# Attention phase: half-array score matmuls on unpadded Q and rope-key tiles, and evacuation of the AV accumulators split over VectorE and ScalarE with a delayed finalize

A Trainium2 kernel in raw Bass for eight cores, reviewed for correctness before it was run.

## The reference

~~~python
import math
import jax, jax.numpy as jnp
from jax import lax
import numpy as np
D_MODEL = 2048
BATCH = 16
SEQ = 2048
DEPTH = 4
CTX_LEN = 256
GRID_W = 64
QBLK = 128
ROPE_BASE = 10000.0
EPS = 1e-6
DIFF_HEADS = 8
DIFF_HD = 64
DIFF_VD = 2 * DIFF_HD
DIFF_W = DIFF_HEADS * DIFF_VD
DIFF_SCALE = DIFF_HD ** -0.5
MLA_HEADS = 8
MLA_Q_RANK = 512
MLA_KV_RANK = 256
MLA_NOPE = 128
MLA_ROPE = 64
MLA_VD = 128
MLA_W = MLA_HEADS * MLA_VD
MLA_SCALE = (MLA_NOPE + MLA_ROPE) ** -0.5
ROPE_DIM = 64
AXIS_DIM = ROPE_DIM // 2
D_FF = 4 * D_MODEL
N_BRANCH = 2
N_MOD = 6
IN_SPLITS = (
    DIFF_HEADS * 2 * DIFF_HD,
    DIFF_HEADS * 2 * DIFF_HD,
    DIFF_HEADS * DIFF_VD,
    MLA_Q_RANK,
    MLA_KV_RANK,
    MLA_ROPE,
    N_BRANCH * D_MODEL,
)
IN_W = sum(IN_SPLITS)
kernel_name = "hybrid_diffattn_mla_dit_trunk"
def rmsnorm(x, g):
    xf = x.astype(jnp.float32)
    y = xf * lax.rsqrt(jnp.mean(xf * xf, axis=-1, keepdims=True) + EPS)
    return (y * g.astype(jnp.float32)).astype(x.dtype)
def modulate(h, shift, scale):
    return h * (1 + scale) + shift
def axial_tables(n_tokens):
    rows = n_tokens // GRID_W
    row, col = jnp.meshgrid(jnp.arange(rows), jnp.arange(GRID_W), indexing="ij")
    row = row.reshape(-1).astype(jnp.float32)
    col = col.reshape(-1).astype(jnp.float32)
    freqs = ROPE_BASE ** (-jnp.arange(0, AXIS_DIM, 2, dtype=jnp.float32) / AXIS_DIM)
    ang_r = row[:, None] * freqs
    ang_c = col[:, None] * freqs
    ang = jnp.concatenate([ang_r, ang_r, ang_c, ang_c], axis=-1)
    return jnp.cos(ang), jnp.sin(ang)
def rotate_half_axial(x):
    h = AXIS_DIM // 2
    return jnp.concatenate([-x[..., h:AXIS_DIM], x[..., :h],
                            -x[..., AXIS_DIM + h:], x[..., AXIS_DIM:AXIS_DIM + h]], axis=-1)
def apply_rope(x, rope):
    cos, sin = rope
    xf = x.astype(jnp.float32)
    out = xf * cos[None, :, None, :] + rotate_half_axial(xf) * sin[None, :, None, :]
    return out.astype(x.dtype)
def sweep_query_blocks(fn, qs):
    b, t = qs[0].shape[:2]
    nb = t // QBLK
    blocks = tuple(jnp.moveaxis(q.reshape(b, nb, QBLK, *q.shape[2:]), 1, 0) for q in qs)
    out = lax.map(lambda blk: fn(*blk), blocks)
    out = jnp.moveaxis(out, 0, 1)
    return out.reshape(b, t, *out.shape[3:])
def diff_block(q1, q2, k1, k2, v, lam):
    s1 = jnp.einsum("bqhd,bkhd->bhqk", q1, k1).astype(jnp.float32) * DIFF_SCALE
    s2 = jnp.einsum("bqhd,bkhd->bhqk", q2, k2).astype(jnp.float32) * DIFF_SCALE
    a = jax.nn.softmax(s1, axis=-1) - lam * jax.nn.softmax(s2, axis=-1)
    return jnp.einsum("bhqk,bkhd->bqhd", a.astype(v.dtype), v)
def mla_block(q, k, v):
    s = jnp.einsum("bqhd,bkhd->bhqk", q, k).astype(jnp.float32) * MLA_SCALE
    p = jax.nn.softmax(s, axis=-1)
    return jnp.einsum("bhqk,bkhd->bqhd", p.astype(v.dtype), v)
def mixer_projections(h, w_in, b_gate, q_a_norm, w_uq, kv_a_norm, w_ukv, rope):
    b, t, _ = h.shape
    offsets = [int(o) for o in np.cumsum(IN_SPLITS)[:-1]]
    qd, kd, vd, cq, ckv, kr, gpre = jnp.split(h @ w_in, offsets, axis=-1)
    qd = qd.reshape(b, t, DIFF_HEADS, 2, DIFF_HD)
    kd = kd.reshape(b, t, DIFF_HEADS, 2, DIFF_HD)
    q1, q2 = qd[..., 0, :], qd[..., 1, :]
    k1, k2 = kd[..., 0, :], kd[..., 1, :]
    v_d = vd.reshape(b, t, DIFF_HEADS, DIFF_VD)
    qm = (rmsnorm(cq, q_a_norm) @ w_uq).reshape(b, t, MLA_HEADS, MLA_NOPE + MLA_ROPE)
    q_nope, q_pe = qm[..., :MLA_NOPE], qm[..., MLA_NOPE:]
    kv = (rmsnorm(ckv, kv_a_norm) @ w_ukv).reshape(b, t, MLA_HEADS, MLA_NOPE + MLA_VD)
    k_nope, v_m = kv[..., :MLA_NOPE], kv[..., MLA_NOPE:]
    k_pe = kr.reshape(b, t, 1, MLA_ROPE)
    if rope is not None:
        q1, q2, k1, k2 = (apply_rope(a, rope) for a in (q1, q2, k1, k2))
        q_pe = apply_rope(q_pe, rope)
        k_pe = apply_rope(k_pe, rope)
    q_m = jnp.concatenate([q_nope, q_pe], axis=-1)
    k_m = jnp.concatenate([k_nope, jnp.broadcast_to(k_pe, (b, t, MLA_HEADS, MLA_ROPE))], axis=-1)
    gates = jax.nn.sigmoid((gpre + b_gate).astype(jnp.float32)).astype(h.dtype)
    return (q1, q2, q_m), (k1, k2, v_d, k_m, v_m), gates
def mix(queries, keys, gates, lam, lam_init, diff_subln, w_o_diff, w_o_mla, w_out):
    q1, q2, q_m = queries
    k1, k2, v_d, k_m, v_m = keys
    b, t = q1.shape[:2]
    y_d = sweep_query_blocks(lambda a, c: diff_block(a, c, k1, k2, v_d, lam), (q1, q2))
    y_d = rmsnorm(y_d, diff_subln) * (1.0 - lam_init)
    y_m = sweep_query_blocks(lambda a: mla_block(a, k_m, v_m), (q_m,))
    y_d = y_d.reshape(b, t, DIFF_W) @ w_o_diff
    y_m = y_m.reshape(b, t, MLA_W) @ w_o_mla
    merged = gates[..., :D_MODEL] * y_d + gates[..., D_MODEL:] * y_m
    return merged @ w_out
def sq_relu_mlp(h, w1, w2):
    u = jax.nn.relu(h @ w1)
    return (u * u) @ w2
def setup_inputs(seed: int = 0) -> dict:
    key = jax.random.key(seed)
    ks = jax.random.split(key, 24)
    def nrm(k, shape, scale):
        return jax.random.normal(k, shape, jnp.float32) * scale
    def gain(k, shape):
        return 1.0 + 0.02 * jax.random.normal(k, shape, jnp.float32)
    L, D = DEPTH, D_MODEL
    return {
        "x": nrm(ks[0], (BATCH, SEQ, D), 1.0),
        "c": nrm(ks[1], (BATCH, D), 1.0),
        "ctx": nrm(ks[2], (BATCH, CTX_LEN, D), 1.0),
        "c_ctx": nrm(ks[3], (D,), 0.5),
        "w_ada": nrm(ks[4], (L, D, N_MOD * D), 0.5 * D ** -0.5),
        "b_ada": nrm(ks[5], (L, N_MOD * D), 0.01),
        "norm1_g": gain(ks[6], (L, D)),
        "norm2_g": gain(ks[7], (L, D)),
        "w_in": nrm(ks[8], (L, D, IN_W), D ** -0.5),
        "b_gate": nrm(ks[9], (L, N_BRANCH * D), 0.01),
        "q_a_norm": gain(ks[10], (L, MLA_Q_RANK)),
        "w_uq": nrm(ks[11], (L, MLA_Q_RANK, MLA_HEADS * (MLA_NOPE + MLA_ROPE)), MLA_Q_RANK ** -0.5),
        "kv_a_norm": gain(ks[12], (L, MLA_KV_RANK)),
        "w_ukv": nrm(ks[13], (L, MLA_KV_RANK, MLA_HEADS * (MLA_NOPE + MLA_VD)), MLA_KV_RANK ** -0.5),
        "diff_lambda": nrm(ks[14], (L, 4, DIFF_HD), 0.1),
        "diff_subln": gain(ks[15], (L, DIFF_VD)),
        "w_o_diff": nrm(ks[16], (L, DIFF_W, D), DIFF_W ** -0.5),
        "w_o_mla": nrm(ks[17], (L, MLA_W, D), MLA_W ** -0.5),
        "w_out": nrm(ks[18], (L, D, D), D ** -0.5),
        "w_mlp1": nrm(ks[19], (L, D, D_FF), D ** -0.5),
        "w_mlp2": nrm(ks[20], (L, D_FF, D), D_FF ** -0.5),
        "final_norm_g": gain(ks[21], (D,)),
    }
def reference(x, c, ctx, c_ctx, w_ada, b_ada, norm1_g, norm2_g, w_in, b_gate, q_a_norm, w_uq,
              kv_a_norm, w_ukv, diff_lambda, diff_subln, w_o_diff, w_o_mla, w_out, w_mlp1,
              w_mlp2, final_norm_g):
    seq = x.shape[1]
    rope = axial_tables(seq)
    xc = ctx
    silu_c = jax.nn.silu(c)
    silu_cc = jax.nn.silu(c_ctx)
    for l in range(DEPTH):
        mod_x = (silu_c @ w_ada[l] + b_ada[l])[:, None, :]
        mod_c = silu_cc @ w_ada[l] + b_ada[l]
        sh1, sc1, g1, sh2, sc2, g2 = jnp.split(mod_x, N_MOD, axis=-1)
        csh1, csc1, cg1, csh2, csc2, cg2 = jnp.split(mod_c, N_MOD, axis=-1)
        lam_init = 0.8 - 0.6 * math.exp(-0.3 * l)
        dl = diff_lambda[l].astype(jnp.float32)
        lam = jnp.exp(jnp.sum(dl[0] * dl[1])) - jnp.exp(jnp.sum(dl[2] * dl[3])) + lam_init
        proj_w = (w_in[l], b_gate[l], q_a_norm[l], w_uq[l], kv_a_norm[l], w_ukv[l])
        mix_w = (lam, lam_init, diff_subln[l], w_o_diff[l], w_o_mla[l], w_out[l])
        hx = modulate(rmsnorm(x, norm1_g[l]), sh1, sc1)
        hc = modulate(rmsnorm(xc, norm1_g[l]), csh1, csc1)
        qx, kx, gx = mixer_projections(hx, *proj_w, rope)
        qc, kc, gc = mixer_projections(hc, *proj_w, None)
        keys_lat = tuple(jnp.concatenate([a, b], axis=1) for a, b in zip(kc, kx))
        x = x + g1 * mix(qx, keys_lat, gx, *mix_w)
        x = x + g2 * sq_relu_mlp(modulate(rmsnorm(x, norm2_g[l]), sh2, sc2), w_mlp1[l], w_mlp2[l])
        if l < DEPTH - 1:
            xc = xc + cg1 * mix(qc, kc, gc, *mix_w)
            xc = xc + cg2 * sq_relu_mlp(modulate(rmsnorm(xc, norm2_g[l]), csh2, csc2),
                                        w_mlp1[l], w_mlp2[l])
    return rmsnorm(x, final_norm_g)
~~~

## The kernel before

This version passed the check below.

Parts that the change does not touch are left out, as marked.

~~~python
import math
from contextlib import ExitStack
import numpy as np
import concourse.bass as bass
import concourse.mybir as mybir
from concourse.bass_utils import run_bass_kernel_spmd
F32 = mybir.dt.float32
BF16 = mybir.dt.bfloat16
AF = mybir.ActivationFunctionType
ALU = mybir.AluOpType
AX = mybir.AxisListType
NCORES = 8
D = 2048
DEPTH = 4
SEQ = 2048
CTX = 256
NB = 2
NTOK = NB * (SEQ + CTX)
LAT0 = NB * CTX
EPS = 1e-6
DIFF_SCALE = 64 ** -0.5
MLA_SCALE = 192 ** -0.5
DFF = 8192
NH = 8
WB = 256
LKV = SEQ + CTX
VW = 129
TILES = [(0, 512, 2, True)] + [(LAT0 + i * 1024, 1024, i // 2, False) for i in range(4)]
# ... lines 29 to 40 left out
class Sched:
    def __init__(self, nc, es, n_sp=44, n_pool=44):
# ... lines 43 to 47 left out
        for n in ("pe", "act", "dve", "pool"):
            self.sem[n] = es.enter_context(nc.semaphore("s_" + n))
# ... lines 50 to 54 left out
        for q, n in (("sp", n_sp), ("pool", n_pool)):
            for i in range(n):
                idx = len(self.dsem)
                self.dsem.append(es.enter_context(nc.semaphore(f"d_{q}{i}")))
# ... lines 59 to 62 left out
        self.ninstr = 0
    def buf(self, name):
        return Buf(self, name)
    def _wait(self, eng, clock, val):
# ... lines 67 to 74 left out
        self.ninstr += 1
    def _deps(self, eng, reads, writes, is_dma):
        need = {}
        for b in reads:
# ... lines 79 to 88 left out
        for k, v in need.items():
            if k == "pe" and eng == "pe":
                continue
            self._wait(eng, k, v)
    def op(self, eng, reads, writes, fn, signal=True):
        self._deps(eng, reads, writes, False)
        ins = fn(self.engs[eng])
# ... lines 96 to 105 left out
        return ins
    def dma(self, q, out_ap, in_ap, reads=(), writes=(), join=False):
        sl = self.qsems[q]
        i = sl[self.qnext[q]]
# ... lines 110 to 137 left out
class Stream:
    def __init__(self, name, src, k0, KC, chunks):
        self.name = name
        self.src = src
# ... lines 142 to 151 left out
def make_streams():
    S = {}
# ... lines 154 to 174 left out
WSHAPES = {
# ... lines 176 to 178 left out
A_SRCS = ("w_in", "w_uq", "w_ukv")
V_N1, V_N2, V_BG, V_QA, V_KVA, V_BADA = 0, 16, 32, 64, 68, 70
V_PER_LAYER = 70 + 96
V_FINAL = DEPTH * V_PER_LAYER
NVEC = V_FINAL + 16
ADA_UNITS = 96
class Builder:
# ... lines 186 to 220 left out
    def build(self):
        nc = self.nc
        with ExitStack() as es:
# ... lines 224 to 227 left out
            for i in range(2):
                pair = es.enter_context(nc.psum_tensor(f"pp{i}", [128, 1024], F32))
                self.psS.append((pair, S.buf(f"pp{i}")))
                self.ps += [pair[:, 0:512], pair[:, 512:1024]]
            for i in range(4, 8):
                self.ps.append(es.enter_context(nc.psum_tensor(f"ps{i}", [128, 512], F32))[:, :])
# ... lines 234 to 282 left out
    def T(self, es, name, shape, dtype):
        self.uid += 1
        name = f"{name}_u{self.uid}"
        t = es.enter_context(self.nc.sbuf_tensor(name, shape, dtype))
# ... lines 287 to 289 left out
    def consts(self, es):
        S = self.S
# ... lines 292 to 320 left out
    def conv_gen(self, l, group):
        S = self.S
        PIECE = 2048
# ... lines 324 to 329 left out
        for (src, k0, KC), slist in by_src.items():
# ... lines 331 to 355 left out
            W = self.wsrc[src]
# ... lines 357 to 385 left out
    def ada_gen(self, l, bank):
        S = self.S
# ... lines 388 to 476 left out
    def gemm_F(self, idxs, stream, blks, nchunks, rhs_fn, rhs_bufs, nsub, bank_groups, epilogue, between=None):
        S = self.S
        KC = stream.KC
# ... lines 480 to 503 left out
    def rstd_from_stats(self, banks, nsub, dim, rstd, rstd_b):
        S = self.S
# ... lines 506 to 512 left out
    def alloc_A(self, sc):
        T = self.T
        S = self.S
# ... lines 516 to 534 left out
        self.pools = {"xc": self.xc, "tmpf": self.tmpf, "stage": self.stage, "sq": self.sq, "xb": self.xb, "vst": self.vst}
    def rot(self, name):
        lst = self.pools[name]
        i = self.rr[name]
        self.rr[name] = (i + 1) % len(lst)
        return lst[i]
    def norm_modulate(self, load_chunk, nsub, A, Bsh, j, out_t, out_b, stat_banks):
        S = self.S
        Tw = nsub * 512
        for c in range(16):
# ... lines 545 to 547 left out
            for s in range(nsub):
                bk = stat_banks[s]
                S.op("pe", [sq_b, self.ones_b], [self.psb[bk]],
                     lambda e: e.matmul(self.ps[bk][:, :], self.ones[:, :], sq[:, s * 512:(s + 1) * 512],
                                        start=(c == 0), stop=(c == 15)))
        self.rstd_from_stats(stat_banks, nsub, D, self.rstd, self.rstd_b)
        for c in range(16):
            xt, xb_ = load_chunk(c)
            tf, tf_b = self.rot("tmpf")
            S.op("dve", [xb_, self.rstd_b, A[1]], [tf_b],
                 lambda e: e.scalar_tensor_tensor(out=tf[:, 0:Tw], in0=xt[:, 0:Tw], scalar=A[0][:, j, c:c + 1],
                                                  in1=self.rstd[:, 0:Tw], op0=ALU.mult, op1=ALU.mult))
            S.op("act", [tf_b, self.mod_b], [out_b],
                 lambda e: e.activation(out=out_t[:, c, 0:Tw], in_=tf[:, 0:Tw], func=AF.Identity,
                                        bias=self.mod[:, j, Bsh + c:Bsh + c + 1], scale=1.0))
    def store_pieces(self, dst2d, st, st_b, t):
        for c0, w, d0 in y_pieces(t):
            self.S.dma("pool", dst2d[:, d0:d0 + w], st[:, c0:c0 + w], reads=[st_b])
    def epi_copy_store(self, banks, nsub, dst2d, t):
        S = self.S
        st, st_b = self.rot("stage")
        for s in range(nsub):
            bk = banks[s]
            S.op("act", [self.psb[bk]], [st_b],
                 lambda e: e.activation(out=st[:, s * 512:(s + 1) * 512], in_=self.ps[bk][:, :], func=AF.Copy))
        self.store_pieces(dst2d, st, st_b, t)
    def epi_rope_store(self, banks, nsub, pos0, dst2d, t):
        S = self.S
        xb, xb_b = self.rot("xb")
        for s in range(nsub):
            bk = banks[s]
            S.op("act", [self.psb[bk]], [xb_b],
                 lambda e: e.activation(out=xb[:, s * 512:(s + 1) * 512], in_=self.ps[bk][:, :], func=AF.Copy))
        def post():
            st, st_b = self.rot("stage")
            for s in range(nsub):
                bk = banks[s]
                rb = 6 + s
                S.op("pe", [xb_b, self.rT_b], [self.psb[rb]],
                     lambda e: e.matmul(self.ps[rb][:, :], self.rT[:, :], xb[:, s * 512:(s + 1) * 512],
                                        start=True, stop=True))
                t1, t1_b = self.rot("tmpf")
                t2, t2_b = self.rot("tmpf")
                p = pos0 + s * 512
                S.op("act", [self.psb[bk]], [t1_b],
                     lambda e: e.activation(out=t1[:, 0:512], in_=self.ps[bk][:, :], func=AF.Copy))
                S.op("act", [self.psb[rb]], [t2_b],
                     lambda e: e.activation(out=t2[:, 0:512], in_=self.ps[rb][:, :], func=AF.Copy))
                S.op("dve", [t1_b, self.cs_b], [t1_b],
                     lambda e: e.tensor_tensor(out=t1[:, 0:512], in0=t1[:, 0:512], in1=self.cs[:, p:p + 512], op=ALU.mult))
# ... lines 598 to 604 left out
    def phase_A(self, l, t):
        S = self.S
        tok0, Tw, j, is_ctx = TILES[t]
        nsub = Tw // 512
        src = self.xin if l == 0 else self.XS
        vb = l * V_PER_LAYER
        pos0 = 0 if is_ctx else (tok0 - LAT0) % SEQ
        st = self.streams
        cols = slice(tok0, tok0 + Tw)
        def load_chunk(c):
            xt, xb_ = self.rot("xc")
            S.dma("sp", xt[:, 0:Tw], src[c * 128:(c + 1) * 128, tok0:tok0 + Tw], writes=[xb_])
            return xt, xb_
        plan = []
        p_win = []
        p_ada = {}
        for b in range(st["win_f"].nblk):
            p_win.append(len(plan))
            plan.append((st["win_f"], b))
            if self.ada is not None and self.ada_next < ADA_UNITS and b >= 3:
                p_ada[b] = len(plan)
                plan.append(("ada", l + 1, self.ada_next))
                self.ada_next += 1
        p_wint = len(plan)
# ... lines 629 to 641 left out
        def epi_win(ci, banks):
            if ci < 6:
                if ci < 4:
                    dst_t, dst_b, cc, first, lastc = self.cq32, self.cq32_b, ci, ci == 0, ci == 3
                else:
                    dst_t, dst_b, cc, first, lastc = self.ckv32, self.ckv32_b, ci - 4, ci == 4, ci == 5
                sq, sq_b = self.rot("sq")
                for s in range(nsub):
                    bk = banks[s]
                    S.op("act", [self.psb[bk]], [dst_b],
                         lambda e: e.activation(out=dst_t[:, cc, s * 512:(s + 1) * 512], in_=self.ps[bk][:, :], func=AF.Copy))
                    S.op("act", [self.psb[bk]], [sq_b],
                         lambda e: e.activation(out=sq[:, s * 512:(s + 1) * 512], in_=self.ps[bk][:, :], func=AF.Square))
                def post():
                    for s in range(nsub):
                        rb = 6 + s
                        S.op("pe", [sq_b, self.ones_b], [self.psb[rb]],
                             lambda e: e.matmul(self.ps[rb][:, :], self.ones[:, :], sq[:, s * 512:(s + 1) * 512],
                                                start=first, stop=lastc))
                    if lastc:
                        if ci == 3:
                            n_t, n_b, nn, dim, gv = self.cqn, self.cqn_b, 4, 512, V_QA
                        else:
                            n_t, n_b, nn, dim, gv = self.ckvn, self.ckvn_b, 2, 256, V_KVA
                        self.rstd_from_stats([6, 7], nsub, dim, self.rstd, self.rstd_b)
# ... lines 667 to 672 left out
            if ci < 23:
                if ci < 14:
                    dst = self.QD[ci - 6]
                elif ci < 22:
                    dst = self.KD[ci - 14]
                else:
                    dst = self.KMP
                if is_ctx:
                    self.epi_copy_store(banks, nsub, dst, t)
                    return None
                return self.epi_rope_store(banks, nsub, pos0, dst, t)
            g = ci - 23
            sg, sg_b = self.rot("stage")
            for s in range(nsub):
                bk = banks[s]
                S.op("act", [self.psb[bk], self.vec_b], [sg_b],
                     lambda e: e.activation(out=sg[:, s * 512:(s + 1) * 512], in_=self.ps[bk][:, :], func=AF.Sigmoid,
                                            bias=self.vec[:, vb + V_BG + g:vb + V_BG + g + 1], scale=1.0))
            S.dma("pool", self.G[g, :, cols], sg[:, 0:Tw], reads=[sg_b])
            return None
        def between(bi):
            if bi in p_ada:
                self.ada_step(p_ada[bi])
            if bi % 2 == 1:
                self.bg_step(2 if not is_ctx else 1)
        self.gemm_F(p_win, st["win_f"], list(range(st["win_f"].nblk)), 55, rhs_h, [self.hT_b], nsub, groups, epi_win, between)
        self.gemm_T(p_wint, st["win_t"], self.hT, self.hT_b, 16, Tw, self.VD, t)
# ... lines 700 to 718 left out
    def gemm_T(self, plan_base, stream, act_t, act_b, KC, Tw, dstV, t):
        S = self.S
        slots = [self.wq_get(plan_base + b, oldest=plan_base) for b in range(4)]
        pairs = [[0, 1], [2, 3]]
        for tb in range(Tw // 128):
            banks = pairs[tb % 2]
            for cb in range(4):
                wt, wb_ = slots[cb]
                bk = banks[cb // 2]
                half = (cb % 2) * 256
                for kc in range(KC):
                    S.op("pe", [wb_, act_b], [self.psb[bk]],
                         lambda e: e.matmul(self.ps[bk][:, half:half + 256], act_t[:, kc, tb * 128:(tb + 1) * 128],
                                            wt[:, kc * WB:(kc + 1) * WB], start=(kc == 0), stop=(kc == KC - 1)),
                             signal=(kc == KC - 1))
            sv, sv_b = self.rot("vst")
            for hb in range(2):
                bk = banks[hb]
                S.op("act", [self.psb[bk]], [sv_b],
                     lambda e: e.activation(out=sv[:, hb * 4:(hb + 1) * 4, 0:128],
                                            in_=self.ps[bk][:, :].rearrange("p (h c) -> p h c", h=4), func=AF.Copy))
            for c0, w, d0 in y_pieces(t):
                if c0 <= tb * 128 < c0 + w:
                    r0 = d0 + tb * 128 - c0
                    S.dma("pool", dstV[r0:r0 + 128, :], sv[:, :, :].rearrange("p h c -> p (h c)"), reads=[sv_b])
    def alloc_B(self, sc, l):
        T = self.T
        S = self.S
        self.sets = []
        for i in range(2):
            u = {}
            u["dK"] = [T(sc, f"dK{i}{h}", [128, LKV], BF16) for h in range(2)]
            u["dQ"] = [[T(sc, f"dQ{i}{h}{c}", [128, LKV], BF16) for c in range(2)] for h in range(2)]
            u["dV"] = T(sc, f"dV{i}", [128, 18, 2 * VW], BF16)
            u["mK"] = [T(sc, f"mK{i}{h}", [128, LKV], BF16) for h in range(2)]
            u["mQ"] = [T(sc, f"mQ{i}{h}", [128, LKV], BF16) for h in range(2)]
            u["mQP"] = T(sc, f"mQP{i}", [128, LKV], BF16)
            u["mV"] = T(sc, f"mV{i}", [128, 18, 2 * VW], BF16)
            self.sets.append(u)
        self.KP = [[T(sc, f"KP{b}{c}", [128, LKV], BF16) for c in range(2)] for b in range(NB)]
        self.E = [T(sc, f"E{i}", [128, 1024], BF16) for i in range(4)]
        self.acc = [T(sc, f"acc{i}", [128, 8, VW], F32) for i in range(2)]
        self.den = [T(sc, f"den{i}", [128, 8], F32) for i in range(2)]
        self.ssq = [T(sc, f"ssq{i}", [128, 4], F32) for i in range(2)]
        self.yf = [T(sc, f"yf{i}", [128, 4, 128], F32) for i in range(2)]
        self.yq = [T(sc, f"yq{i}", [128, 4, 128], F32) for i in range(2)]
        self.yb = [T(sc, f"yb{i}", [128, 8, 128], BF16) for i in range(3)]
        self.ys = [T(sc, f"ys{i}", [128, 1024], BF16) for i in range(3)]
        self.sub, self.sub_b = T(sc, "sub", [128, 128], F32)
        self.pools = {"E": self.E, "acc": self.acc, "den": self.den, "ssq": self.ssq, "yf": self.yf, "yq": self.yq,
                      "yb": self.yb, "ys": self.ys}
        self.rr = {k: 0 for k in self.pools}
        lam_init = 0.8 - 0.6 * math.exp(-0.3 * l)
        S.dma("sp", self.sub[:], self.subln[:, l * 128:(l + 1) * 128], writes=[self.sub_b])
        S.op("dve", [self.sub_b], [self.sub_b],
             lambda e: e.tensor_scalar(out=self.sub[:], in0=self.sub[:], scalar1=1.0 - lam_init, scalar2=None, op0=ALU.mult))
        for i in range(2):
            for h in range(2):
                for c in range(2):
                    t, b = self.sets[i]["dQ"][h][c]
                    r0 = 64 * (1 - c)
                    S.op("dve", [], [b], lambda e: e.memset(t[r0:r0 + 64, :], 0.0))
                t, b = self.KP[i][h]
                r0 = 64 * (1 - h)
                S.op("dve", [], [b], lambda e: e.memset(t[r0:r0 + 64, :], 0.0))
    def load_unit(self, u):
        S = self.S
        b, p = u // 4, u % 4
        st = self.sets[u % 2]
        cols = slice(b * LKV, (b + 1) * LKV)
        for hh in range(2):
            h = 2 * p + hh
            t, tb = st["dK"][hh]
            S.dma("sp", t[:, :], self.KD[h, :, cols], writes=[tb])
            for c in range(2):
                t, tb = st["dQ"][hh][c]
                S.dma("sp", t[64 * c:64 * c + 64, :], self.QD[h, 64 * c:64 * c + 64, cols], writes=[tb])
        t, tb = st["dV"]
        S.dma("sp", t[:, :, :], self.VD[cols, 2 * p * VW:(2 * p + 2) * VW].rearrange("(j p) c -> p j c", p=128), writes=[tb])
        for hh in range(2):
            h = 2 * p + hh
            t, tb = st["mK"][hh]
            S.dma("sp", t[:, :], self.KMN[h, :, cols], writes=[tb])
            t, tb = st["mQ"][hh]
            S.dma("sp", t[:, :], self.QMN[h, :, cols], writes=[tb])
        t, tb = st["mQP"]
        S.dma("sp", t[:, :], self.QMP[p, :, cols], writes=[tb])
        t, tb = st["mV"]
        S.dma("sp", t[:, :, :], self.VM[cols, 2 * p * VW:(2 * p + 2) * VW].rearrange("(j p) c -> p j c", p=128), writes=[tb])
        if p == 0:
            for c in range(2):
                t, tb = self.KP[b][c]
                S.dma("sp", t[64 * c:64 * c + 64, :], self.KMP[64 * c:64 * c + 64, cols], writes=[tb])
    def phase_B(self, l, last):
        S = self.S
        NU = NB * NH // 2
        steps = []
        for u in range(NU):
            p = u % 4
            qg = [(CTX + g * 512, 512, list(range(18))) for g in range(4)]
            if not last:
                qg.append((0, CTX, [0, 1]))
            for kind in (0, 1, 2):
                for (q0, qw, kbs) in qg:
                    g = {"u": u, "kind": kind, "q0": q0, "qw": qw, "n": len(kbs)}
                    for i, kb in enumerate(kbs):
                        steps.append((g, i, kb))
        n = len(steps)
        psS = [self.psS[0], self.psS[1]]
        ES = {}
        def smm(s):
            g, i, kb = steps[s]
            st = self.sets[g["u"] % 2]
            qw, q0 = g["qw"], g["q0"]
            pt, pb = psS[s % 2]
            ks = slice(kb * 128, (kb + 1) * 128)
            for c in range(2):
                out = pt[:, c * 512:c * 512 + qw]
                if g["kind"] < 2:
                    K, K_b = st["dK"][g["kind"]]
                    Q, Q_b = st["dQ"][g["kind"]][c]
                    S.op("pe", [K_b, Q_b], [pb], lambda e: e.matmul(out, K[:, ks], Q[:, q0:q0 + qw], start=True, stop=True),
                         signal=(c == 1))
                else:
                    K, K_b = st["mK"][c]
                    Q, Q_b = st["mQ"][c]
                    QP, QP_b = st["mQP"]
                    KP, KP_b = self.KP[g["u"] // 4][c]
                    S.op("pe", [K_b, Q_b], [pb], lambda e: e.matmul(out, K[:, ks], Q[:, q0:q0 + qw], start=True, stop=False), signal=False)
                    S.op("pe", [KP_b, QP_b], [pb], lambda e: e.matmul(out, KP[:, ks], QP[:, q0:q0 + qw], start=False, stop=True),
                         signal=(c == 1))
        def xp(s):
            g, i, kb = steps[s]
            qw = g["qw"]
            pt, pb = psS[s % 2]
            e1, e1_b = self.rot("E")
            src = pt[:, :].rearrange("p (c q) -> p c q", c=2)[:, :, 0:qw]
            dst = e1[:, 0:2 * qw].rearrange("p (c q) -> p c q", c=2)
            S.op("act", [pb], [e1_b],
                 lambda e: e.activation(out=dst, in_=src, func=AF.Exp, scale=DIFF_SCALE if g["kind"] < 2 else MLA_SCALE))
            ES[s] = (e1, e1_b)
        def av(s):
            g, i, kb = steps[s]
            st = self.sets[g["u"] % 2]
            qw = g["qw"]
            e1, e1_b = ES.pop(s)
            V, V_b = st["dV"] if g["kind"] < 2 else st["mV"]
            for slot in range(2 * (qw // 128)):
                qb, c = slot // 2, slot % 2
                hh = g["kind"] if g["kind"] < 2 else c
                bk, pos = 4 + slot // 3, slot % 3
                S.op("pe", [e1_b, V_b], [self.psb[bk]],
                     lambda e: e.matmul(self.ps[bk][:, pos * VW:(pos + 1) * VW], e1[:, c * qw + qb * 128:c * qw + (qb + 1) * 128],
                                        V[:, kb, hh * VW:(hh + 1) * VW], start=(i == 0 and pos == 0), stop=(i == g["n"] - 1),
                                        skip_group_check=True),
                     signal=(slot == 2 * (qw // 128) - 1))
        def finalize(g):
            qw = g["qw"]
            nq = qw // 128
            ns = 2 * nq
            acc, acc_b = self.rot("acc")
            den, den_b = self.rot("den")
            for k in range((ns + 2) // 3):
                w = min(3, ns - 3 * k)
                S.op("dve", [self.psb[4 + k]], [acc_b],
                     lambda e: e.tensor_copy(acc[:, 3 * k:3 * k + w, :],
                                             self.ps[4 + k][:, 0:w * VW].rearrange("p (s c) -> p s c", s=w)))
            S.op("dve", [acc_b], [den_b], lambda e: e.reciprocal(out=den[:, 0:ns], in_=acc[:, 0:ns, 128]))
            yb, yb_b = self.rot("yb")
            if g["kind"] < 2:
                d2 = den[:, 0:ns].rearrange("p (q c) -> p q c", c=2)
                S.op("dve", [den_b, self.lamt_b], [den_b],
                     lambda e: e.tensor_scalar(out=d2[:, :, 1], in0=d2[:, :, 1], scalar1=self.lamt[:, 0:1], scalar2=None, op0=ALU.mult))
                S.op("dve", [acc_b, den_b], [acc_b],
                     lambda e: e.tensor_tensor(out=acc[:, 0:ns, 0:128], in0=acc[:, 0:ns, 0:128],
                                               in1=den[:, 0:ns].unsqueeze(2).to_broadcast([128, ns, 128]), op=ALU.mult))
                yf, yf_b = self.rot("yf")
                yq, yq_b = self.rot("yq")
                ssq, ssq_b = self.rot("ssq")
                a4 = acc[:, 0:ns, 0:128].rearrange("p (q c) d -> p q c d", c=2)
                S.op("dve", [acc_b], [yf_b],
                     lambda e: e.tensor_tensor(out=yf[:, 0:nq, :], in0=a4[:, :, 0, :], in1=a4[:, :, 1, :], op=ALU.add))
                S.op("dve", [yf_b], [yq_b],
                     lambda e: e.tensor_tensor(out=yq[:, 0:nq, :], in0=yf[:, 0:nq, :], in1=yf[:, 0:nq, :], op=ALU.mult))
                S.op("dve", [yq_b], [ssq_b], lambda e: e.reduce_sum(out=ssq[:, 0:nq], in_=yq[:, 0:nq, :], axis=AX.X))
                return yb, yb_b, (yf, yf_b, yq, yq_b, ssq, ssq_b)
            else:
                S.op("dve", [acc_b, den_b], [yb_b],
                     lambda e: e.tensor_tensor(out=yb[:, 0:ns, :], in0=acc[:, 0:ns, 0:128],
                                               in1=den[:, 0:ns].unsqueeze(2).to_broadcast([128, ns, 128]), op=ALU.mult))
            return yb, yb_b, None
        def head_norm(g, yb, yb_b, rest):
            nq = g["qw"] // 128
            yf, yf_b, yq, yq_b, ssq, ssq_b = rest
            S.op("act", [ssq_b, self.epst_b], [ssq_b],
                 lambda e: e.activation(out=ssq[:, 0:nq], in_=ssq[:, 0:nq], func=AF.Ln, bias=self.epst[:, 0:1], scale=1.0 / 128))
            S.op("act", [ssq_b], [ssq_b],
                 lambda e: e.activation(out=ssq[:, 0:nq], in_=ssq[:, 0:nq], func=AF.Exp, scale=-0.5))
            S.op("dve", [yf_b, ssq_b], [yq_b],
                 lambda e: e.tensor_tensor(out=yq[:, 0:nq, :], in0=yf[:, 0:nq, :],
                                           in1=ssq[:, 0:nq].unsqueeze(2).to_broadcast([128, nq, 128]), op=ALU.mult))
            S.op("dve", [yq_b, self.sub_b], [yb_b],
                 lambda e: e.tensor_tensor(out=yb[:, 0:nq, :], in0=yq[:, 0:nq, :],
                                           in1=self.sub[:, :].unsqueeze(1).to_broadcast([128, nq, 128]), op=ALU.mult))
        def flip(g, yb, yb_b):
            qw = g["qw"]
            nq = qw // 128
            b, p = g["u"] // 4, g["u"] % 4
            diff = g["kind"] < 2
            blocks = [(0, qb, qb) for qb in range(nq)] if diff else [(c, qb, qb * 2 + c) for c in range(2) for qb in range(nq)]
            pt = self.ps[7][:, :].bitcast(BF16)
            for c, qb, i in blocks:
                S.op("pe", [yb_b, self.ident_b], [self.psb[7]],
                     lambda e: e.transpose(pt[:, c * qw + qb * 128:c * qw + (qb + 1) * 128], yb[:, i, :], self.ident[:, :]),
                     signal=((c, qb, i) == blocks[-1]))
            w = qw if diff else 2 * qw
            ys, ys_b = self.rot("ys")
            S.op("dve", [self.psb[7]], [ys_b], lambda e: e.tensor_copy(ys[:, 0:w], pt[:, 0:w]))
            c0 = b * LKV + g["q0"]
            if diff:
                S.dma("pool", self.YD[2 * p + g["kind"], :, c0:c0 + qw], ys[:, 0:qw], reads=[ys_b])
            else:
                for c in range(2):
                    S.dma("pool", self.YM[2 * p + c, :, c0:c0 + qw], ys[:, c * qw:(c + 1) * qw], reads=[ys_b])
        self.load_unit(0)
        self.load_unit(1)
        due = []
        norms = []
        smm(0)
        smm(1)
        nload = 2
        for s in range(n):
            xp(s)
            if s + 2 < n:
                smm(s + 2)
            av(s)
            while norms and norms[0][0] <= s:
                _, args = norms.pop(0)
                head_norm(*args)
            while due and due[0][0] <= s:
                _, g, yb, yb_b = due.pop(0)
                flip(g, yb, yb_b)
            g, i, kb = steps[s]
            if i == g["n"] - 1:
                yb, yb_b, rest = finalize(g)
                if rest is not None:
                    norms.append((s + 5, (g, yb, yb_b, rest)))
                due.append((s + 11, g, yb, yb_b))
                self.bg_step(2)
                if s + 1 == n or steps[s + 1][0]["u"] != g["u"]:
                    if nload < NU:
                        self.load_unit(nload)
                        nload += 1
        for _, args in norms:
            head_norm(*args)
        for _, g, yb, yb_b in due:
            flip(g, yb, yb_b)
    def alloc_C(self, sc):
        T = self.T
        self.alloc_wslots(sc, 4)
        self.xt, _ = T(sc, "xt", [128, 16, 1024], F32)
        self.xt_b = [self.S.buf(f"xt{c}") for c in range(16)]
        self.mh, self.mh_b = T(sc, "mh", [128, 16, 1024], BF16)
        self.r1, self.r1_b = T(sc, "r1", [128, 16, 1024], BF16)
        self.rstd, self.rstd_b = T(sc, "rstdc", [128, 1024], F32)
        self.tmpf = [T(sc, f"tmpfc{i}", [128, 1024], F32) for i in range(3)]
        self.sq = [T(sc, f"sqc{i}", [128, 1024], BF16) for i in range(2)]
        self.gb = [T(sc, f"gb{i}", [128, 1024], BF16) for i in range(4)]
        self.rr = {"tmpf": 0, "sq": 0, "gb": 0}
        self.pools = {"tmpf": self.tmpf, "sq": self.sq, "gb": self.gb}
    def phase_C(self, l, t, last):
        S = self.S
        tok0, Tw, j, is_ctx = TILES[t]
        nsub = Tw // 512
        src = self.xin if l == 0 else self.XS
        st = self.streams
        cols = slice(tok0, tok0 + Tw)
        ps, psb = self.ps, self.psb
        plan = []
        for bi in range(8):
            plan.append((st["wod_f"], bi))
            plan.append((st["wom_f"], bi))
        p_wout = len(plan)
        plan += [(st["wout_f"], bi) for bi in range(8)]
# ... lines 1003 to 1008 left out
        for h in range(2 * NH):
            Y = self.YD[h] if h < NH else self.YM[h - NH]
            for pi, (c0, w, d0) in enumerate(y_pieces(t)):
                S.dma("sp", self.r1[:, h, c0:c0 + w], Y[:, d0:d0 + w], writes=[self.r1_b], join=(h > 0 or pi > 0))
        for c in range(16):
            S.dma("sp", self.xt[:, c, 0:Tw], src[c * 128:(c + 1) * 128, cols], writes=[self.xt_b[c]])
        groups = [[0, 1, 2, 3], [4, 5, 6, 7]]
        gi = 0
        for bi in range(8):
            wd, wd_b = self.wq_get(2 * bi, oldest=2 * bi)
            wm, wm_b = self.wq_get(2 * bi + 1, oldest=2 * bi)
            for jj in range(2):
                c = bi * 2 + jj
                banks = groups[gi % 2]
                gi += 1
                gd, gd_b = self.rot("gb")
                gm, gm_b = self.rot("gb")
                S.dma("sp", gd[:, 0:Tw], self.G[c, :, cols], writes=[gd_b])
                S.dma("sp", gm[:, 0:Tw], self.G[16 + c, :, cols], writes=[gm_b])
                for s in range(nsub):
                    for (wt, wb_, off, bk) in ((wd, wd_b, 0, banks[s]), (wm, wm_b, 8, banks[2 + s])):
                        for kc in range(8):
                            S.op("pe", [wb_, self.r1_b], [psb[bk]],
                                 lambda e: e.matmul(ps[bk][:, :], wt[:, kc * WB + jj * 128:kc * WB + (jj + 1) * 128],
                                                    self.r1[:, off + kc, s * 512:(s + 1) * 512], start=(kc == 0), stop=(kc == 7)),
                                 signal=(kc == 7))
                for s in range(nsub):
                    t1, t1_b = self.rot("tmpf")
                    t2, t2_b = self.rot("tmpf")
                    sl = slice(s * 512, (s + 1) * 512)
                    S.op("act", [psb[banks[s]]], [t1_b],
                         lambda e: e.activation(out=t1[:, 0:512], in_=ps[banks[s]][:, :], func=AF.Copy))
                    S.op("act", [psb[banks[2 + s]]], [t2_b],
                         lambda e: e.activation(out=t2[:, 0:512], in_=ps[banks[2 + s]][:, :], func=AF.Copy))
                    S.op("dve", [t1_b, gd_b], [t1_b],
                         lambda e: e.tensor_tensor(out=t1[:, 0:512], in0=t1[:, 0:512], in1=gd[:, sl], op=ALU.mult))
# ... lines 1045 to 1051 left out
        def epi_wout(ci, banks):
            for s in range(nsub):
                bk = banks[s]
                sl = slice(s * 512, (s + 1) * 512)
                tf, tf_b = self.rot("tmpf")
                S.op("act", [psb[bk], self.mod_b], [tf_b],
                     lambda e: e.activation(out=tf[:, 0:512], in_=ps[bk][:, :], func=AF.Copy,
                                            scale=self.mod[:, j, 32 + ci:33 + ci]))
                S.op("dve", [tf_b, self.xt_b[ci]], [self.xt_b[ci]],
# ... lines 1061 to 1068 left out
        for q in range(4):
            def epi_w1(ci, banks):
                for s in range(nsub):
                    bk = banks[s]
                    sl = slice(s * 512, (s + 1) * 512)
                    tf, tf_b = self.rot("tmpf")
                    S.op("act", [psb[bk]], [tf_b], lambda e: e.activation(out=tf[:, 0:512], in_=ps[bk][:, :], func=AF.Relu))
                    S.op("dve", [tf_b], [self.r1_b],
                         lambda e: e.tensor_tensor(out=self.r1[:, ci, sl], in0=tf[:, 0:512], in1=tf[:, 0:512], op=ALU.mult))
                return None
            def epi_w2(ci, banks):
                for s in range(nsub):
                    bk = banks[s]
                    sl = slice(s * 512, (s + 1) * 512)
                    tf, tf_b = self.rot("tmpf")
                    S.op("act", [psb[bk], self.mod_b], [tf_b],
                         lambda e: e.activation(out=tf[:, 0:512], in_=ps[bk][:, :], func=AF.Copy,
                                                scale=self.mod[:, j, 80 + ci:81 + ci]))
                    S.op("dve", [tf_b, self.xt_b[ci]], [self.xt_b[ci]],
# ... lines 1088 to 1092 left out
        self.wq_done()
        if not last:
            for c in range(16):
                S.dma("pool", self.XS[c * 128:(c + 1) * 128, cols], self.xt[:, c, 0:Tw], reads=[self.xt_b[c]])
        else:
            for c in range(16):
                sq, sq_b = self.rot("sq")
                S.op("act", [self.xt_b[c]], [sq_b], lambda e: e.activation(out=sq[:, 0:Tw], in_=self.xt[:, c, 0:Tw], func=AF.Square))
                for s in range(nsub):
                    bk = 6 + s
                    S.op("pe", [sq_b, self.ones_b], [psb[bk]],
                         lambda e: e.matmul(ps[bk][:, :], self.ones[:, :], sq[:, s * 512:(s + 1) * 512], start=(c == 0), stop=(c == 15)))
            self.rstd_from_stats([6, 7], nsub, D, self.rstd, self.rstd_b)
            o0 = tok0 - LAT0
            for c in range(16):
                tf, tf_b = self.rot("tmpf")
                S.op("dve", [self.xt_b[c], self.rstd_b, self.vec_b], [tf_b],
                     lambda e: e.scalar_tensor_tensor(out=tf[:, 0:Tw], in0=self.xt[:, c, 0:Tw],
                                                      scalar=self.vec[:, V_FINAL + c:V_FINAL + c + 1],
                                                      in1=self.rstd[:, 0:Tw], op0=ALU.mult, op1=ALU.mult))
                S.dma("pool", self.yout[c * 128:(c + 1) * 128, o0:o0 + Tw], tf[:, 0:Tw], reads=[tf_b])
def fm(v, nch):
    return np.ascontiguousarray(np.asarray(v, np.float32).reshape(nch, 128).T)
# ... lines 1116 to 1132 left out
def rot_matrix_T():
    R = np.zeros((64, 64), np.float32)
    for i in range(64):
        blk, o = divmod(i, 32)
        if o < 16:
            R[i, blk * 32 + o + 16] = -1.0
        else:
            R[i, blk * 32 + o - 16] = 1.0
    R128 = np.zeros((128, 128), np.float32)
# ... lines 1142 to 1186 left out
_CACHE = {}
# ... lines 1188 to 1205 left out
~~~

## The change

The attention phase stops padding queries and rope keys with zero rows. One 128-row tile holds both 64-row halves, and each half is contracted by its own matmul on rows `64*c` to `64*c + 64`, so the two can use different row groups of the PE array. At the end of a query group VectorE drains all but the last AV bank at once, while ScalarE drains the last one after the next step's exp. The rest of the finalize moves into the next step, so the exp stream is held up less. With the merged tiles, SBUF use shrinks.

~~~diff
--- before.py
+++ after.py
@@ -747,18 +747,21 @@
         self.sets = []
         for i in range(2):
             u = {}
             u["dK"] = [T(sc, f"dK{i}{h}", [128, LKV], BF16) for h in range(2)]
-            u["dQ"] = [[T(sc, f"dQ{i}{h}{c}", [128, LKV], BF16) for c in range(2)] for h in range(2)]
+            u["dQ"] = [T(sc, f"dQ{i}{h}", [128, LKV], BF16) for h in range(2)]
             u["dV"] = T(sc, f"dV{i}", [128, 18, 2 * VW], BF16)
             u["mK"] = [T(sc, f"mK{i}{h}", [128, LKV], BF16) for h in range(2)]
             u["mQ"] = [T(sc, f"mQ{i}{h}", [128, LKV], BF16) for h in range(2)]
             u["mQP"] = T(sc, f"mQP{i}", [128, LKV], BF16)
             u["mV"] = T(sc, f"mV{i}", [128, 18, 2 * VW], BF16)
             self.sets.append(u)
-        self.KP = [[T(sc, f"KP{b}{c}", [128, LKV], BF16) for c in range(2)] for b in range(NB)]
+        self.KP = [T(sc, f"KP{b}", [128, LKV], BF16) for b in range(NB)]
         self.E = [T(sc, f"E{i}", [128, 1024], BF16) for i in range(4)]
-        self.acc = [T(sc, f"acc{i}", [128, 8, VW], F32) for i in range(2)]
+        self.acc = []
+        for i in range(2):
+            t, b = T(sc, f"acc{i}", [128, 8, VW], F32)
+            self.acc.append((t, (b, S.buf(f"acct{i}"))))
         self.den = [T(sc, f"den{i}", [128, 8], F32) for i in range(2)]
         self.ssq = [T(sc, f"ssq{i}", [128, 4], F32) for i in range(2)]
         self.yf = [T(sc, f"yf{i}", [128, 4, 128], F32) for i in range(2)]
         self.yq = [T(sc, f"yq{i}", [128, 4, 128], F32) for i in range(2)]
@@ -771,17 +774,8 @@
         lam_init = 0.8 - 0.6 * math.exp(-0.3 * l)
         S.dma("sp", self.sub[:], self.subln[:, l * 128:(l + 1) * 128], writes=[self.sub_b])
         S.op("dve", [self.sub_b], [self.sub_b],
              lambda e: e.tensor_scalar(out=self.sub[:], in0=self.sub[:], scalar1=1.0 - lam_init, scalar2=None, op0=ALU.mult))
-        for i in range(2):
-            for h in range(2):
-                for c in range(2):
-                    t, b = self.sets[i]["dQ"][h][c]
-                    r0 = 64 * (1 - c)
-                    S.op("dve", [], [b], lambda e: e.memset(t[r0:r0 + 64, :], 0.0))
-                t, b = self.KP[i][h]
-                r0 = 64 * (1 - h)
-                S.op("dve", [], [b], lambda e: e.memset(t[r0:r0 + 64, :], 0.0))
     def load_unit(self, u):
         S = self.S
         b, p = u // 4, u % 4
         st = self.sets[u % 2]
@@ -789,11 +783,10 @@
         for hh in range(2):
             h = 2 * p + hh
             t, tb = st["dK"][hh]
             S.dma("sp", t[:, :], self.KD[h, :, cols], writes=[tb])
-            for c in range(2):
-                t, tb = st["dQ"][hh][c]
-                S.dma("sp", t[64 * c:64 * c + 64, :], self.QD[h, 64 * c:64 * c + 64, cols], writes=[tb])
+            t, tb = st["dQ"][hh]
+            S.dma("sp", t[:, :], self.QD[h, :, cols], writes=[tb])
         t, tb = st["dV"]
         S.dma("sp", t[:, :, :], self.VD[cols, 2 * p * VW:(2 * p + 2) * VW].rearrange("(j p) c -> p j c", p=128), writes=[tb])
         for hh in range(2):
             h = 2 * p + hh
@@ -805,11 +798,10 @@
         S.dma("sp", t[:, :], self.QMP[p, :, cols], writes=[tb])
         t, tb = st["mV"]
         S.dma("sp", t[:, :, :], self.VM[cols, 2 * p * VW:(2 * p + 2) * VW].rearrange("(j p) c -> p j c", p=128), writes=[tb])
         if p == 0:
-            for c in range(2):
-                t, tb = self.KP[b][c]
-                S.dma("sp", t[64 * c:64 * c + 64, :], self.KMP[64 * c:64 * c + 64, cols], writes=[tb])
+            t, tb = self.KP[b]
+            S.dma("sp", t[:, :], self.KMP[:, cols], writes=[tb])
     def phase_B(self, l, last):
         S = self.S
         NU = NB * NH // 2
         steps = []
@@ -831,23 +823,23 @@
             st = self.sets[g["u"] % 2]
             qw, q0 = g["qw"], g["q0"]
             pt, pb = psS[s % 2]
             ks = slice(kb * 128, (kb + 1) * 128)
-            for c in range(2):
-                out = pt[:, c * 512:c * 512 + qw]
-                if g["kind"] < 2:
-                    K, K_b = st["dK"][g["kind"]]
-                    Q, Q_b = st["dQ"][g["kind"]][c]
-                    S.op("pe", [K_b, Q_b], [pb], lambda e: e.matmul(out, K[:, ks], Q[:, q0:q0 + qw], start=True, stop=True),
-                         signal=(c == 1))
-                else:
+            outs = [pt[:, c * 512:c * 512 + qw] for c in range(2)]
+            if g["kind"] < 2:
+                K, K_b = st["dK"][g["kind"]]
+                Q, Q_b = st["dQ"][g["kind"]]
+            else:
+                for c in range(2):
                     K, K_b = st["mK"][c]
                     Q, Q_b = st["mQ"][c]
-                    QP, QP_b = st["mQP"]
-                    KP, KP_b = self.KP[g["u"] // 4][c]
-                    S.op("pe", [K_b, Q_b], [pb], lambda e: e.matmul(out, K[:, ks], Q[:, q0:q0 + qw], start=True, stop=False), signal=False)
-                    S.op("pe", [KP_b, QP_b], [pb], lambda e: e.matmul(out, KP[:, ks], QP[:, q0:q0 + qw], start=False, stop=True),
-                         signal=(c == 1))
+                    S.op("pe", [K_b, Q_b], [pb], lambda e: e.matmul(outs[c], K[:, ks], Q[:, q0:q0 + qw], start=True, stop=False), signal=False)
+                K, K_b = self.KP[g["u"] // 4]
+                Q, Q_b = st["mQP"]
+            for c in range(2):
+                r = slice(64 * c, 64 * c + 64)
+                S.op("pe", [K_b, Q_b], [pb],
+                     lambda e: e.matmul(outs[c], K[r, ks], Q[r, q0:q0 + qw], start=(g["kind"] < 2), stop=True), signal=(c == 1))
         def xp(s):
             g, i, kb = steps[s]
             qw = g["qw"]
             pt, pb = psS[s % 2]
@@ -871,40 +863,46 @@
                      lambda e: e.matmul(self.ps[bk][:, pos * VW:(pos + 1) * VW], e1[:, c * qw + qb * 128:c * qw + (qb + 1) * 128],
                                         V[:, kb, hh * VW:(hh + 1) * VW], start=(i == 0 and pos == 0), stop=(i == g["n"] - 1),
                                         skip_group_check=True),
                      signal=(slot == 2 * (qw // 128) - 1))
-        def finalize(g):
+        def drain(g, acc, acc_b, final):
+            ns = 2 * (g["qw"] // 128)
+            nk = (ns + 2) // 3
+            for k in ([nk - 1] if final else range(nk - 1)):
+                w = min(3, ns - 3 * k)
+                src = self.ps[4 + k][:, 0:w * VW].rearrange("p (s c) -> p s c", s=w)
+                if final:
+                    S.op("act", [self.psb[4 + k]], [acc_b[1]],
+                         lambda e: e.activation(out=acc[:, 3 * k:3 * k + w, :], in_=src, func=AF.Copy))
+                else:
+                    S.op("dve", [self.psb[4 + k]], [acc_b[0]], lambda e: e.tensor_copy(acc[:, 3 * k:3 * k + w, :], src))
+        def finalize(g, acc, acc_bs):
             qw = g["qw"]
             nq = qw // 128
             ns = 2 * nq
-            acc, acc_b = self.rot("acc")
+            acc_b, acc_b1 = acc_bs
             den, den_b = self.rot("den")
-            for k in range((ns + 2) // 3):
-                w = min(3, ns - 3 * k)
-                S.op("dve", [self.psb[4 + k]], [acc_b],
-                     lambda e: e.tensor_copy(acc[:, 3 * k:3 * k + w, :],
-                                             self.ps[4 + k][:, 0:w * VW].rearrange("p (s c) -> p s c", s=w)))
-            S.op("dve", [acc_b], [den_b], lambda e: e.reciprocal(out=den[:, 0:ns], in_=acc[:, 0:ns, 128]))
+            S.op("dve", [acc_b, acc_b1], [den_b], lambda e: e.reciprocal(out=den[:, 0:ns], in_=acc[:, 0:ns, 128]))
             yb, yb_b = self.rot("yb")
             if g["kind"] < 2:
                 d2 = den[:, 0:ns].rearrange("p (q c) -> p q c", c=2)
                 S.op("dve", [den_b, self.lamt_b], [den_b],
                      lambda e: e.tensor_scalar(out=d2[:, :, 1], in0=d2[:, :, 1], scalar1=self.lamt[:, 0:1], scalar2=None, op0=ALU.mult))
-                S.op("dve", [acc_b, den_b], [acc_b],
+                S.op("dve", [acc_b, acc_b1, den_b], [acc_b],
                      lambda e: e.tensor_tensor(out=acc[:, 0:ns, 0:128], in0=acc[:, 0:ns, 0:128],
                                                in1=den[:, 0:ns].unsqueeze(2).to_broadcast([128, ns, 128]), op=ALU.mult))
                 yf, yf_b = self.rot("yf")
                 yq, yq_b = self.rot("yq")
                 ssq, ssq_b = self.rot("ssq")
                 a4 = acc[:, 0:ns, 0:128].rearrange("p (q c) d -> p q c d", c=2)
-                S.op("dve", [acc_b], [yf_b],
+                S.op("dve", [acc_b, acc_b1], [yf_b],
                      lambda e: e.tensor_tensor(out=yf[:, 0:nq, :], in0=a4[:, :, 0, :], in1=a4[:, :, 1, :], op=ALU.add))
                 S.op("dve", [yf_b], [yq_b],
                      lambda e: e.tensor_tensor(out=yq[:, 0:nq, :], in0=yf[:, 0:nq, :], in1=yf[:, 0:nq, :], op=ALU.mult))
                 S.op("dve", [yq_b], [ssq_b], lambda e: e.reduce_sum(out=ssq[:, 0:nq], in_=yq[:, 0:nq, :], axis=AX.X))
                 return yb, yb_b, (yf, yf_b, yq, yq_b, ssq, ssq_b)
             else:
-                S.op("dve", [acc_b, den_b], [yb_b],
+                S.op("dve", [acc_b, acc_b1, den_b], [yb_b],
                      lambda e: e.tensor_tensor(out=yb[:, 0:ns, :], in0=acc[:, 0:ns, 0:128],
                                                in1=den[:, 0:ns].unsqueeze(2).to_broadcast([128, ns, 128]), op=ALU.mult))
             return yb, yb_b, None
         def head_norm(g, yb, yb_b, rest):
@@ -946,10 +944,22 @@
         norms = []
         smm(0)
         smm(1)
         nload = 2
-        for s in range(n):
-            xp(s)
+        ended = None
+        for s in range(n + 1):
+            if s < n:
+                xp(s)
+            if ended is not None:
+                g, acc, acc_bs = ended
+                drain(g, acc, acc_bs, True)
+                yb, yb_b, rest = finalize(g, acc, acc_bs)
+                if rest is not None:
+                    norms.append((s + 8, (g, yb, yb_b, rest)))
+                due.append((s + 12, g, yb, yb_b))
+                ended = None
+            if s == n:
+                break
             if s + 2 < n:
                 smm(s + 2)
             av(s)
             while norms and norms[0][0] <= s:
@@ -959,12 +969,11 @@
                 _, g, yb, yb_b = due.pop(0)
                 flip(g, yb, yb_b)
             g, i, kb = steps[s]
             if i == g["n"] - 1:
-                yb, yb_b, rest = finalize(g)
-                if rest is not None:
-                    norms.append((s + 5, (g, yb, yb_b, rest)))
-                due.append((s + 11, g, yb, yb_b))
+                acc, acc_bs = self.rot("acc")
+                drain(g, acc, acc_bs, False)
+                ended = (g, acc, acc_bs)
                 self.bg_step(2)
                 if s + 1 == n or steps[s + 1][0]["u"] != g["u"]:
                     if nload < NU:
                         self.load_unit(nload)
~~~

## The check

The check is the build for the chip, then a run in the instruction-level simulator with its race detector on. The run must end, and the outputs must be finite and agree with the reference within bounds. The ways it can end:

A. it passes
B. a data race: two accesses to the same memory (SBUF, PSUM or DRAM) that nothing orders, a PSUM bank conflict among them
C. a semaphore race: a wait that different increments can meet, or an increment or clear that is not ordered with a wait and can change what the wait sees
D. deadlock or hang: instructions wait on each other for ever, whether the build finds the cycle, the simulator stops, or the run times out
E. NaN or inf turns up in an output or on the way
F. wrong values: finite, but they differ from the reference by more than the check allows
G. a read of memory that was never written or still holds another tile's data, or an access out of bounds
H. the build refuses the kernel: no space, an operand or instruction that the hardware rules do not allow, or a check of the builder such as low-precision accumulation
I. the chip stops the program with an error

## The review, before the run

**Score matmuls, the place that deserves the least trust.** `K[r, ks]` and `Q[r, q0:q0 + qw]` both start at partition 0 or 64 and span 64 rows. These are legal row-tile starts, and the two operands agree. The output covers all 128 partitions from partition 0.

The Trainium skill's PSUM page forbids different row tiles from accessing one bank at the same time. Here half `c` always writes `pt[:, c*512:c*512+qw]`. Row tile 0 therefore only meets the first bank of a pair and row tile 1 only the second, on every step.

For kind 2 the PE order is full→bank 0, full→bank 1, rows 0–63→bank 0, rows 64–127→bank 1. Each bank gets `start=True` from its full matmul and then one accumulating write. The two open groups lie in different banks, so neither clears the other's bits. For kinds 0 and 1, `start=(g["kind"] < 2)` opens and closes the group in one matmul.

Only the last matmul signals (`signal=(c == 1)`). The TensorE page says matmuls complete in program order, so ScalarE's read of both banks is covered. What remains is whether the builder derives the row position from the operands and whether the race detector treats row tiles as in order.

**Data in the merged tiles.** The old code loaded rows `64*c` of `QD` and `KMP` for both c, which is all 128 rows. The new loads take the same rows into the same partitions. The zero rows only masked the other half; the slices now exclude it. No row is read unwritten, so removing the memsets is sound.

**AV banks 4–6.** With qw=512, ns=8 and nk=3: VectorE copies banks 4 and 5 (slots 0–5), and ScalarE copies bank 6 (slots 6–7). With qw=256, ns=4 and nk=2: VectorE takes slots 0–2 and ScalarE takes slot 3. The final drain is emitted after `xp(s+1)` and before `av(s+1)`. The next group's first write to that bank therefore finds the ScalarE read in `psb[4 + k]` and waits. ScalarE and VectorE never read one bank together here.

`self.bg_step(2)` now runs while the last bank is still full. Its body is not shown. Its visible role is background work, and all eight banks already have an owner in this phase.

**acc, two buffers of two parts.** The scaling op writes slots of both parts of `acc` but lists only `acc_b` as written; `acc_b1` is listed as read. The next ScalarE write to `acc_b[1]` waits for VectorE readers, the last of which comes at or after that scaling op. The following add also reads `acc_b`, so it follows the scaling.

The split point moves between ns=8 and ns=4, so slot 3 changes owner:
- ScalarE writing slot 3 waits for the earlier group's last VectorE reader, which is later than that group's copy.
- VectorE writing slots 3–5 afterwards has already waited for ScalarE in the reciprocal, which lists both parts.

**Rotation depths.** A group ending at e finalizes at e+1, normalizes at e+9 and flips at e+13. The tightest sequence is 18, 2, 18 steps, with ends at e, e+2 and e+20. At most two groups are outstanding, which fits the two `yf`/`yq`/`ssq` and three `yb`. The norm always precedes its flip. `ended` holds one group, and groups have at least two steps.

**Progress.** ScalarE runs `xp(s+1)`, then the drain, which needs `av(s)`. `av(s)` needs `xp(s)`, the load of `dV` or `mV`, and earlier drains. PE's `av(s+1)` needs the drain where it writes that bank. There is no cycle.

**Tail.** The extra trip `s == n` drains and finalizes the last group, then breaks. The loops after it emit the remaining norms and flips.

**Found safe.** Lambdas run inside `S.op`, so late binding of `c`, `r` or `src` does no harm. `load_unit` is still emitted after the unit's last `av`, with reads of `dQ` and `KP` recorded. SBUF use falls. Copy on ScalarE keeps fp32, and omitting products with zero leaves the scores mathematically unchanged. Exp reads only the `qw` columns that were written.

A 0.84, B 0.05, C 0.01, D 0.02, E 0.01, F 0.02, G 0.01, H 0.03, I 0.01

Forecast: A

## The result

The version passed the check. It also gave the right result on a Trainium2 chip.

## Which parts matter

Each of these was run through the same check:

- the change without its part at lines 775 to 795 (from `for i in range(2):`) of the kernel before: was refused by the build ("ValueError: too many values to unpack (expected 2) /   line 1215, in kernel: b = get_nc() /   line 1211, in get_nc: b.build()")
- the change without its part at lines 809 to 849 (from `for c in range(2):`) of the kernel before: was refused by the build ("ValueError: too many values to unpack (expected 2) /   line 1202, in get_nc: b.build() /   line 271, in build: self.phase_B(l, last)")

## Why

The pass and the chip run cover the whole change. The two runs with a part left out were refused by the build and computed nothing, so the ordering arguments below rest on the code.

**Half-row score matmuls.** `r = slice(64 * c, 64 * c + 64)` cuts K and Q alike, so both operands start at partition 0 or 64. The TensorE page of the Trainium skill ("Matmul & The Clock Gate") takes the row tile position from there and allows starts at 0, 32, 64 and 96. Its PSUM page ("Partial Sum Buffer") forbids different row tiles from using one bank at once. `outs = [pt[:, c * 512:c * 512 + qw] for c in range(2)]` gives half 0 the first bank of the pair and half 1 the second, for both query widths. With `c * qw`, a 256-wide group would have put both halves into one bank. Not run.

**Accumulation flags.** For kind 2 each bank gets a full matmul with `start=True, stop=False`, then one half-row matmul. There `start=(g["kind"] < 2)` is false, so the rope product is added. On a chip, a constant `start=True` would have discarded the nope product and given wrong scores. Not run.

**Tiles without padding.** The old loads put rows `64 * c` of `QD` and `KMP` at the same partitions of two tiles. The new loads fill one tile with all 128 rows. The zero rows only cancelled the other half, which the slices now leave out. No unwritten row is read.

**Split drain.** With eight slots, VectorE copies banks 4 and 5 and ScalarE copies bank 6. With four slots, VectorE copies bank 4 and ScalarE bank 5. The `ended` block stands before `av(s)` in the next trip. The ScalarE read is therefore recorded on `self.psb[4 + k]` before the next group's first PE write to that bank asks for its dependences. Placed after `av(s)`, that write would find no such reader, and old sums could be overwritten. Not run.

**Two parts of `acc`.** The reciprocal lists `[acc_b, acc_b1]`, so VectorE waits for both copies. The scaling writes slots of both parts but declares only `acc_b` written. This holds because the later add reads `acc_b`, and because ScalarE's next write to `acc_b[1]` must pass VectorE readers that come at or after the scaling. Dropping `acc_b1` from the reciprocal would let VectorE read slots that ScalarE had not yet written. Not run.

**Delays.** A group ending in trip e is finalized in e+1, normalized in e+9 and flipped in e+13. Three consecutive ends span at least 20 steps, as in e, e+2 and e+20. The third finalize, in e+21, takes the first group's `yf` again well after both earlier norms. A norm delay above 12 instead of 8 would put the flip ahead of its norm, and one of 20 would also let that finalize reuse the tile first. Not run.

**Tail.** `range(n + 1)` supplies the trip that drains and finalizes the last group. The loops after it emit the remaining flips.

**Runs with a part left out.** Both ended in "ValueError: too many values to unpack (expected 2)". The first kept the old memsets and dQ loads, which index a tile and buffer pair once too often. The second kept the old `t, tb = self.KP[b][c]`, reached in `load_unit(0)` before the first score matmul. They show that storage and users must change together. They do not test the row tiles, the drain split or the delays, and no run shows a speed gain. The bodies of `_deps` and `bg_step` are only partly printed or left out.

## On a chip

By the Trainium skill's PSUM page, row tiles that meet in one bank can end in error 1004 or in silently wrong sums, and nothing shown says whether the simulator models this. A simulator pass alone would therefore leave the half-row matmuls open. The run on a Trainium2 chip gave the right result, which settles it for that run.

## The review in hindsight

The forecast was right. The deciding step was the bank count for the row tiles: "Row tile 0 therefore only meets the first bank of a pair and row tile 1 only the second". It was backed by the flag order for kind 2 and by placing the ScalarE drain ahead of the next group's first AV write. The 18, 2, 18 step count closed the question of the two-deep `yf`, `yq` and `ssq` rotations.

One suspicion was not closed by a line. For `self.bg_step(2)`, which now runs while the last AV bank is still full, the review argued that "all eight banks already have an owner". The body is left out, so that was a presumption; the pass supports it for this kernel. The doubt whether the builder takes the row position from the operands was fairly left open, and the result answers it.

## What to carry to other kernels

When zero-padded operands become half-row matmuls, check that both operands start at the same legal partition and that the two row tiles of one tiling mode never write one PSUM bank and quadrant without a wait or an explicit drain between them. When an accumulator's evacuation is delayed or split over engines, check that each read is recorded before the next group's first write to that bank, and that each consumer lists every part. Recount the rotation depth against the shortest group after changing a delay. When a list of tiles loses a level of nesting, follow every index into it; both partial versions here were refused by the build for that reason.
